# A change to a kernel

A Trainium2 kernel in raw Bass. Each change is traced through the code before it is run; then its result is given, and at the end why.

## The inputs

From the reference program:

~~~python
D_MODEL = 1024
BATCH = 1
SEQ = 256
DEPTH = 1
HEAD_DIM = 64
SCALE = HEAD_DIM ** -0.5
NEG_INF = -1e30
EPS = 1e-6
A_GROUPS = ((128, 1), (512, 4), (2048, 16))
A_HEADS_PER_GROUP = 4
A_HEADS = A_HEADS_PER_GROUP * len(A_GROUPS)
A_WIDTH = A_HEADS * HEAD_DIM
A_OUT = A_HEADS_PER_GROUP * HEAD_DIM
A_BLOCK = max(w // d for w, d in A_GROUPS)
LRU_WIDTH = D_MODEL // 2
LRU_BLOCKS = 8
LRU_BLOCK_DIM = LRU_WIDTH // LRU_BLOCKS
CONV_WIDTH = 4
LRU_C = 8.0
C_HEADS = 8
C_WIDTH = C_HEADS * HEAD_DIM
MOBA_BLOCK = 256
MOBA_TOPK = 3
MOBA_Q_CHUNK = 32
REL_BUCKETS = 32
REL_MAX_DIST = 2048
REL_HEADS = A_HEADS + C_HEADS
FFN_HIDDEN = -(-8 * D_MODEL // (3 * 256)) * 256
IN_SIZES = (A_WIDTH, A_WIDTH, A_WIDTH, LRU_WIDTH, LRU_WIDTH, C_WIDTH, C_WIDTH, C_WIDTH, 3 * D_MODEL)
IN_COLS = sum(IN_SIZES)
DEPTH_2 = 2
ROPE_THETA = 10000.0
Q_BLOCK = 128
A_HEADS_2 = 8
A_KV_HEADS = 2
A_WINDOW = 128
B_HEADS = 4
IDX_HEADS = 4
IDX_DIM = 64
IDX_TOPK_MAX = 256
C_HEADS_2 = 4
C_NOPE = 64
def setup_inputs(seed=0):
    out = dict(first_inputs(seed))
    for name, value in second_inputs(seed + 1).items():
        if name != "x":
            out[name + "_2"] = value
    return out
def setup_inputs(seed=0):
    import zlib
    import numpy as np
    out = dict(_drawn_inputs(seed))
    spreads = {}
    factors = {'lru_ba': 8.0,
     'lru_bx': 6.514,
     'attn_sinks_2': 5.63,
     'c_q_norm_g_2': 4.216,
     'c_kv_norm_g_2': 8.0}
    for name, (base, spread) in spreads.items():
        noise = np.random.default_rng([zlib.crc32(name.encode()), seed]).standard_normal(out[name].shape)
        drawn = base * np.exp(spread * noise) if base else spread * noise
        out[name] = jnp.asarray(drawn.astype(out[name].dtype))
    for name, factor in factors.items():
        out[name] = (out[name] * factor).astype(out[name].dtype)
    return out
~~~

## The kernel

This version passes the check below. Parts that the changes do not touch are left out, as marked.

~~~python
import math
from contextlib import ExitStack
import numpy as np
import concourse.bass as bass
from concourse import mybir
F32 = mybir.dt.float32
F32R = mybir.dt.float32r
ALU = mybir.AluOpType
ACT = mybir.ActivationFunctionType
AX = mybir.AxisListType
P = 128
S = 256
TT = S // P
D = 1024
KD = D // P
NEG = -1e30
SEL = -3e38
HD = 64
A_HEADS, A_GROUPS, A_PER = 12, 3, 4
C_HEADS = 8
# ... lines 21 to 27 left out
SCALE = HD ** -0.5
# ... lines 29 to 39 left out
TW = 2048
# ... lines 41 to 48 left out
T_PA, T_PB, T_PC, T_WO = 31, 32, 34, 36
T_FFN = 40
FFN_E = FFN // 256
T_L = T_FFN + 3 * FFN_E
# ... lines 53 to 85 left out
        order.extend((kind, e, part) for part in range(parts_of(kind, e)))
# ... lines 87 to 111 left out
def moe_tile(l, kind, e, part=0):
# ... lines 113 to 129 left out
        for i, (kind, e, part) in enumerate(RAW_ORDER):
            if kind in "PQ":
                add(i % RAW, 4 if kind == "P" else 2, pair_at, pair_tile(l, kind, e, part))
# ... lines 133 to 149 left out
L_SINGLES = [(7, 512, 0), (9, 768, 1)]
L_SIZES = {J_UQ: 768, J_UKV: 512, J_RT: 128, **{2 * q + half: 4 * L_PAIRS[q][1] for q in range(3) for half in range(2)}}
U_L0, U_PER = 14, 12
MIX_BANK = ((3, 4), (5, 3))
OUT_BANK = (0, 6)
WARM = {0: 2, 1: 3, 9: 1, 10: 1, 11: 1, 12: 2}
def rel_bucket(dist):
    max_exact = REL_BUCKETS // 2
    d = np.maximum(dist, 0)
    df = np.maximum(d, 1).astype(np.float32)
# ... lines 160 to 163 left out
C_FOUR, C_UP, C_SLOT = 1152, 1280, 1408
SLOTS = 3 * P
C_ALL = C_SLOT + SLOTS
# ... lines 167 to 173 left out
    for dim, cc, ss in ((64, C_CC, C_SS), (32, C_CC16, C_SS16)):
# ... lines 175 to 196 left out
def spread(ap, at, n):
    dims = [list(x) for x in ap.ap]
    dims.insert(at, [0, n])
    return bass.AP(ap.tensor, ap.offset, dims)
# ... lines 201 to 207 left out
    def __init__(self, eng, sem, base=0, per=0, turn=0):
        self.eng, self.sem, self.base, self.per, self.turn, self.n = eng, sem, base, per, turn, 0
    def __call__(self, ins, apart=None):
# ... lines 211 to 218 left out
def build(nc, I, out):
    with ExitStack() as ctx:
        def sb(name, shape, dt=F32):
            return ctx.enter_context(nc.sbuf_tensor(name, shape, dt))
        def sem(name):
            return ctx.enter_context(nc.semaphore(name))
        ps = ctx.enter_context(nc.psum_tensor("ps", [P, 8, 512], F32))
# ... lines 226 to 228 left out
        whi = sb("whi", [P, 3, TW], F32R)
        wlo = sb("wlo", [P, 3, TW], F32R)
        act_both = sb("act_both", [P, KD, 2, S], F32R)
        act_hi, act_lo = act_both[:, :, 0, :], act_both[:, :, 1, :]
        mix_hi = sb("mix_hi", [P, 10, S], F32R)
        mix_lo = sb("mix_lo", [P, 10, S], F32R)
        hid_hi, hid_lo = mix_hi[:, 8:10, :], mix_lo[:, 8:10, :]
        hid2_hi, hid2_lo = mix_hi[:, 0:2, :], mix_lo[:, 0:2, :]
        x_tok = sb("x_tok", [P, TT, D])
        cst = sb("cst", [P, C_ALL])
# ... lines 239 to 245 left out
        ident = cst[:, C_ID:C_ID + P]
        def carve(at, *shape):
            n = int(np.prod(shape))
            assert at + n <= arena_w
            v = arena[:, at:at + n]
            if len(shape) == 2:
                return v.rearrange("p (a b) -> p a b", a=shape[0])
            if len(shape) == 3:
                return v.rearrange("p (a b c) -> p a b c", a=shape[0], b=shape[1])
            return v
        R1, R2, R3 = 0, 30 * 256, 50 * 256
# ... lines 257 to 267 left out
        diag2 = carve(R2 + 2048, TT, P)
# ... lines 269 to 356 left out
        pair_silu_at, pair_prod_at = pbuf[:, 0, 512:768], pbuf[:, 1, 512:768]
        relu_t = [pbuf[:, :, :].rearrange("p a b -> p (a b)")[:, 0:1024], pbuf[:, :, :].rearrange("p a b -> p (a b)")[:, 1024:1536]]
# ... lines 359 to 364 stand in the diff
            sm_at[0] += n
            assert sm_at[0] <= 360
# ... lines 367 to 370 left out
        rstd = tiny(2)
# ... lines 372 to 392 left out
        g_col = sb("g_col", [P, 3 * KD])
# ... lines 394 to 397 left out
        bias_dram = nc.dram_tensor("bias_rows", (20, 2 * S), F32, kind="Internal")
        raw_in = [sem(f"raw_in{i}") for i in range(RAW)]
        hi_made, lo_made, tile_used = sem("hi_made"), sem("lo_made"), sem("tile_used")
        ring_free, cols_half, first_rows = sem("ring_free"), sem("cols_half"), sem("first_rows")
        p_read = sem("p_read")
        lay_in, c2_in = sem("lay_in"), sem("c2_in")
        tok_ready = sem("tok_ready")
        tr_full, tr_hi, tr_lo = sem("tr_full"), sem("tr_hi"), sem("tr_lo")
        var_ready, rstd_ready = sem("var_ready"), sem("rstd_ready")
# ... lines 407 to 409 left out
        gate_sum, up_sum = sem("gate_sum"), sem("up_sum")
        pair_silu, pair_prod, pair_turned, pair_hidden, pair_used = (sem("pair_silu"), sem("pair_prod"), sem("pair_turned"),
                                                                     sem("pair_hidden"), sem("pair_used"))
# ... lines 413 to 418 stand in the diff
        prm_full, prm_sb = sem("prm_full"), sem("prm_sb")
        sc_full, l_ready, p_ready, pt_full, pt_ready, pv_full, o_ready = (
# ... lines 421 to 446 left out
        early_out, row_out = sem("early_out"), sem("row_out")
# ... lines 448 to 450 left out
        def apart(eng, semaphore, value):
            if isinstance(value, int):
                eng.wait_ge(semaphore, value)
                return
            with eng.register() as awaited:
# ... lines 456 to 465 stand in the diff
                heads = [g * A_PER + i for g in range(A_GROUPS)]
                w = S if t else P
                return dict(t=t, w=w, n=3, low=[x % 2 for x in heads], joint=True, par=u % 2, slot=u % 4, probs=u % 2 * 768, one_bank=False, scale=SCALE,
# ... lines 469 to 616 left out
                    n = pair_tile(l, "P", x, i)
# ... lines 618 to 652 left out
        def _(pool):
# ... lines 654 to 703 left out
            for l in range(LAYERS):
# ... lines 705 to 751 left out
                pool.wait_ge(ring_free, l * 8 + (N_COL + 8))
# ... lines 753 to 758 left out
        def _(pe):
            link = Chain(pe, pe_seq)
            def tile_ready(c, v=0):
                pe.wait_ge(lo_made, v * 3 + (c + 1))
            def three(o, ah, al, bh, bl, first, last):
                pe.matmul(o, ah, bh, start=first, stop=False)
                pe.matmul(o, ah, bl, start=False, stop=False)
                return pe.matmul(o, al, bh, start=False, stop=last)
            def cols_tile(c, v, bank, n, rows, parts=(0, 1)):
                tile_ready(c, v)
                s = c % 3
                wh = whi[:, s, 0:KD * n].rearrange("p (k c) -> p k c", k=KD)
                wl = wlo[:, s, 0:KD * n].rearrange("p (k c) -> p k c", k=KD)
                for part in parts:
                    m = slice(part * P, (part + 1) * P)
                    for k in range(KD):
                        f, g = k == 0, k == KD - 1
                        if rows:
                            o = ps[:, bank, part * 256:part * 256 + n]
                            last = three(o, act_hi[:, k, m], act_lo[:, k, m], wh[:, k, :], wl[:, k, :], f, g)
                        else:
                            o = ps[:, bank, part * 256:(part + 1) * 256]
# ... lines 781 to 804 stand in the diff
                    for i in range(4):
                        k = 4 * half + i
                        cols = src[:, t, half * 512:half * 512 + 512].rearrange("p (d j) -> p j d", j=4)[:, i, :] if by_four else \
                            src[:, t, k * P:(k + 1) * P]
                        x = pe.transpose(ps[:, first_bank + 2 * t + half, i * P:(i + 1) * P], cols, ident)
                    x.then_inc(tr_full, 1)
            def scores(u, n, lk):
                pe.wait_ge(l_ready, n - 1 if u["one_bank"] else n) if not (isinstance(n, int) and n == 0) else None
# ... lines 813 to 828 left out
            def keep_warm(bank, n, rows=idle_rows):
                for _ in range(n):
                    pe.matmul(ps[:, bank, :].rearrange("p (a b) -> p a b", a=2), rows[:, 0, 0:P], rows, start=True, stop=True)
# ... lines 832 to 860 left out
            pe.transpose(ps[:, 2, 0:KD], g_rows, ident[0:KD, 0:KD]).then_inc(gmix_full, 1)
            keep_warm(3, 6)
            for t in range(TT):
                pe.wait_ge(diag_set, t + 1)
                for k in range(KD):
                    o = ps[:, 4 + k // 2, (k % 2) * S + t * P:(k % 2) * S + (t + 1) * P]
# ... lines 867 to 878 stand in the diff
                wl = wlo[:, c % 3, :].rearrange("p (k c) -> p k c", k=KD)
                for part in parts:
                    m = slice(part * P, (part + 1) * P)
                    for k in range(KD):
                        if k:
                            pe.matmul(ps[:, bank + part, 0:256], wl[:, k, m], act_hi[:, k, :], start=False, stop=False)
                        x = pe.matmul(ps[:, bank + part, :].rearrange("p (a b) -> p a b", a=2), wh[:, k, m], act_both[:, k, :, :],
# ... lines 886 to 893 stand in the diff
                o = ps[:, 0, 0:256]
# ... lines 895 to 913 stand in the diff
                wl = wlo[:, s % 3, :].rearrange("p (k c) -> p k c", k=4)
                m = slice(t * P, (t + 1) * P)
# ... lines 916 to 920 left out
                if t:
                    x.then_inc(tile_used, 1)
            for s in range(N_COL):
# ... lines 924 to 926 left out
                if 9 <= s < 17:
                    pe.wait_ge(ring_free, 9)
# ... lines 929 to 931 left out
                paired = isinstance(COL_TILES[s], tuple)
# ... lines 933 to 939 stand in the diff
                    if COL_TILES[s][1] == 0:
                        pe.wait_ge(ring_free, s)
# ... lines 942 to 973 left out
                if s == 28:
                    pe.wait_ge(o_ready, 14)
                    pe.wait_ge(pt_ready, 14)
                    for q in range(6):
                        src = o_a[:, :, q * P:(q + 1) * P] if q < 2 else o_c[:, :, (q - 2) * P:(q - 1) * P]
# ... lines 979 to 982 left out
            def project(c, bank, kk, k0, t):
                wh = whi[:, c % 3, :].rearrange("p (k c) -> p k c", k=kk)
                wl = wlo[:, c % 3, :].rearrange("p (k c) -> p k c", k=kk)
# ... lines 986 to 999 left out
            pe.wait_ge(ring_free, N_COL - 1)
# ... lines 1001 to 1003 left out
            pe.wait_ge(ring_free, N_COL)
            project(T_PA, 0, 2, 0, 0).then_inc(tile_used, 1)
            pe.wait_ge(hb_lo, 1)
            for j in range(2):
                tile_ready(T_PB + j)
                project(T_PB + j, 4 + 2 * j, 4, 2, 0)
                project(T_PB + j, 5 + 2 * j, 4, 2, 1).then_inc(tile_used, 1)
            pe.wait_ge(p_read, 1)
            for j in range(2):
# ... lines 1013 to 1016 left out
                project(T_PC + j, 2 * j + 1, 4, 6, 1).then_inc(tile_used, 1)
            pe.wait_ge(p_read, 3)
            for j in range(4):
# ... lines 1020 to 1045 stand in the diff
                with pe.Fori(2, count) as e:
                    gate_up(c0 - 1, v0 + e, e)
                    down(c0 + 1, v0 + e, e, False, False)
                down(c0 + 3 * count - 1, v0, count, False, True)
            experts(T_FFN, 0, FFN_E)
            for l in range(LAYERS):
                v = l * (L_TILES // 3)
                lk = link
                def half_columns(q, half, t, each=None, rounded=None, remainders=None):
                    w = L_PAIRS[q][1]
                    n = T_L + 3 * v + 2 * q + half
                    wh, wl = (x[:, n % 3, 0:4 * w].rearrange("p (k c) -> p k c", k=4) for x in (whi, wlo))
                    o, m = ps[:, t, 0:w], slice(t * P, (t + 1) * P)
                    if rounded is None:
                        for i in range(4):
                            k = 4 * half + i
                            if each is not None:
                                each(k)
                            x = three(o, act_hi[:, k, m], act_lo[:, k, m], wh[:, i, :], wl[:, i, :], k == 0, k == KD - 1)
                        return x
                    rounded()
                    for i in range(4):
                        k = 4 * half + i
                        pe.matmul(o, act_hi[:, k, m], wh[:, i, :], start=k == 0, stop=False)
                        pe.matmul(o, act_hi[:, k, m], wl[:, i, :], start=False, stop=False)
                    remainders()
                    for i in range(4):
                        k = 4 * half + i
# ... lines 1074 to 1089 stand in the diff
                    keep_warm(2, 4)
                    turn(x_tok, 0, l * 8 - 4, first_bank=2)
                    for half in range(2):
                        tile_ready(T_L + half, v)
                        for t in range(TT):
# ... lines 1095 to 1097 left out
                            x = half_columns(0, half, t, None, lambda: pe.wait_ge(tr_hi, l * 12 + 2 * t + half - 3),
# ... lines 1099 to 1101 left out
                        x.then_inc(tile_used, 1)
# ... lines 1103 to 1108 left out
                def pairs(c0, n):
# ... lines 1110 to 1112 left out
                def pair_columns(q, half, t):
                    if half == 0:
                        pe.wait_ge(ring_free, l * 8 + (N_COL + 2 * q - 1 + t))
# ... lines 1116 to 1119 left out
                    if t == 1:
                        x.then_inc(tile_used, 1)
                def columns(i):
                    j, c0, bank = L_SINGLES[i]
                    pe.wait_ge(ring_free, l * 8 + (N_COL + 5 + i))
                    cols_tile(T_L + j, v, bank, 256, True)
                def up_queries():
# ... lines 1127 to 1130 left out
                    wh = whi[:, s, 0:768].rearrange("p (k c) -> p k c", k=2)
# ... lines 1132 to 1342 left out
                    n = pair_tile(l, "P", x, i)
# ... lines 1344 to 1459 left out
        def _(act):
# ... lines 1461 to 1469 left out
            def turned_hi(n, dst, first_bank):
                for t in range(TT):
                    for half in range(2):
                        act.wait_ge(tr_full, n * 4 + (2 * t + half + 1))
                        act.activation(dst[:, 4 * half:4 * half + 4, t * P:(t + 1) * P],
                                       ps[:, first_bank + 2 * t + half, :].rearrange("p (k c) -> p k c", k=4), ACT.Copy).then_inc(tr_hi, 1)
# ... lines 1476 to 1489 left out
            def probs_out(u, n):
# ... lines 1491 to 1494 left out
                act.activation(pt[:, 0:m], banks(2, 4)[:, 0:m], ACT.Copy).then_inc(pt_ready, 1)
            act.dma_start(ident, I["shape_consts"][:, 0:P]).then_inc(c_in, 16)
# ... lines 1497 to 1503 left out
            for k in range(KD):
                act.wait_ge(k_full, k // 2 + 1)
                x = act.activation(act_hi[:, k, :], ps[:, 4 + k // 2, (k % 2) * S:(k % 2 + 1) * S], ACT.Copy, scale=g_col[:, k:k + 1])
                if k % 2:
                    x.then_inc(k_hi, 1)
            def sum_squares(nth):
                for t in range(TT):
                    for half in range(2):
# ... lines 1512 to 1523 stand in the diff
                if t:
                    act.wait_ge(tile_used, s + 1)
                else:
                    act.wait_ge(first_rows, HALVES_DONE.index(s) + 1)
                if ct == 6:
                    dst = va[:, t, 0:512]
                elif ct == 17:
                    dst = vc[:, t, :]
                else:
# ... lines 1533 to 1535 left out
                    dst = gates[:, t, c:c + 512]
                act.activation(dst, ps[:, (s - 1 + t) % 2, :], ACT.Sigmoid if ct == 19 + 2 * G_NOW else ACT.Copy).then_inc(ring_free, 1)
            def evac(s):
# ... lines 1539 to 1543 left out
                act.wait_ge(tile_used, s + 1)
                src = ps[:, s % 2, :].rearrange("p (a b) -> p a b", a=2)
                if ct < 3:
                    dst = qa[:, 2 * ct:2 * ct + 2, :]
                elif ct < 6:
                    dst = ka[:, 2 * (ct - 3):2 * (ct - 3) + 2, :]
                elif ct < 9:
                    dst = va[:, :, (ct - 6) * 256:(ct - 5) * 256]
                elif ct < 11:
                    if ct == 9:
                        act.wait_ge(pad_zero, 1)
                        act.wait_ge(k_lo, 4)
                    dst = xbp[:, 2 * (ct - 9):2 * (ct - 9) + 2, 3:3 + S]
                elif ct < 13:
                    dst = gb[:, 2 * (ct - 11):2 * (ct - 11) + 2, :]
                elif ct < 15:
                    dst = qc[:, 2 * (ct - 13):2 * (ct - 13) + 2, :]
                elif ct < 17:
                    dst = kc[:, 2 * (ct - 15):2 * (ct - 15) + 2, :]
                if ct < 3 or 13 <= ct < 15:
                    dst = dst.rearrange("p a (t q) -> p (a t) q", q=P)
                    src = backward(src.rearrange("p a (t q) -> p (a t) q", q=P))
                act.activation(dst, src, ACT.Copy).then_inc(ring_free, 1)
            for s in range(N_COL):
# ... lines 1568 to 1596 left out
                if s == 24:
                    act.wait_ge(gelu_in, 1)
                    act.activation(gelu_t, gelu_t, ACT.Tanh, scale=0.7978845608028654).then_inc(gelu_tanh, 1)
# ... lines 1600 to 1615 left out
                if s in (29, 30):
                    if s == 29:
                        act.wait_ge(ring_free, 29)
# ... lines 1619 to 1622 left out
            act.activation(mix_hi[:, 2:6, :], xc, ACT.Copy).then_inc(hb_hi, 1)
# ... lines 1624 to 1627 left out
            for j in range(2):
                act.wait_ge(merged_turned, j + 1)
                act.activation(act_hi[:, 4 * j:4 * j + 4, :], banks(2 * j, 2 * j + 2).rearrange("p (k s) -> p k s", s=S), ACT.Copy)\
                    .then_inc(m_hi, 1)
            split_hi(T_WO + 2)
# ... lines 1633 to 1644 stand in the diff
                def hidden(e, c, v, dst=hid_hi):
                    act.wait_ge(t_ready, e + 1)
# ... lines 1647 to 1655 stand in the diff
                silu(1, c0 + 2, v0)
                split_hi(c0 + 6, v0)
                def body(e, last):
# ... lines 1659 to 1668 left out
                hidden(count - 1, None, 0, hid2_hi)
            experts(T_FFN, 0, FFN_E)
            for l in range(LAYERS):
# ... lines 1672 to 1680 stand in the diff
                act.dma_start(sinks, rows_of(I["attn_sinks_2"][l])).then_inc(lay_in, 16)
# ... lines 1682 to 1684 left out
                def evac_pair(q, t):
                    if t == 0:
                        act.wait_ge(cols_half, l * 3 + q + 1)
                    else:
                        act.wait_ge(tile_used, l * L_TILES + (T_L + 2 * q + 2))
                    c0, w = L_PAIRS[q]
                    dst, src = h[:, t, c0:c0 + w], ps[:, t, 0:w]
# ... lines 1692 to 1701 stand in the diff
                    for i, (dst, b0, n) in enumerate(pieces):
                        src = banks(bank, bank + 2)[0:k, b0 * P:(b0 + n) * P].rearrange("p (a b) -> p a b", b=S)
                        x = act.activation(dst, src, ACT.Copy)
                    x.then_inc(tb_free, 1)
                def split(j):
                    split_hi(T_L + j, v, L_SIZES.get(j, TW))
# ... lines 1708 to 1713 stand in the diff
                    split(3)
# ... lines 1715 to 1725 left out
                act.wait_ge(ring_free, l * 8 + (N_COL + 3))
# ... lines 1727 to 1732 left out
                act.wait_ge(ring_free, l * 8 + (N_COL + 4))
# ... lines 1734 to 1750 left out
                act.wait_ge(tile_used, l * L_TILES + (T_L + J_UQ + 1))
# ... lines 1752 to 1810 left out
                def silu(p):
                    e = MOE_SEQ[p]
                    for q in range(2 if wide(e) else 1):
                        j = first_product(p) + q
                        if wide(e) and q == 0:
                            act.wait_ge(m_gu, l * 4 + e + 1)
                        else:
                            act.wait_ge(tile_used, moe_used(l, "B", e))
                        act.activation(silu_at[j % 2], ps[:, GU_BANKS[j % 2], 0:256], ACT.Silu).then_inc(m_silu, 1)
# ... lines 1820 to 1825 left out
                    act.wait_ge(pair_used, pair_tile(l, "P", x, 3) + 1)
# ... lines 1827 to 1870 left out
        def _(dve):
            link = Chain(dve, dve_seq)
            def split_lo(c, v=0, n=TW):
                dve.wait_ge(hi_made, v * 3 + (c + 1))
                dve.tensor_tensor(wlo[:, c % 3, 0:n], raw_of(c, v)[:, 0:n], whi[:, c % 3, 0:n].bitcast(F32), ALU.subtract)\
                    .then_inc(lo_made, 1)
# ... lines 1877 to 1896 left out
                lk(dve.scalar_tensor_tensor(out=p, in0=scores_at(u), scalar=u["scale"], in1=u["bias"], op0=ALU.mult, op1=ALU.add))
# ... lines 1898 to 1941 left out
            for s in range(N_COL):
# ... lines 1943 to 2001 left out
                if s == 29:
# ... lines 2003 to 2008 left out
                    for b in range(3):
                        a = (0, 6, 8)[b]
                        dve.wait_ge(ot_hi, b + 1)
                        dve.tensor_tensor(mix_lo[:, a:a + 2, :].rearrange("p a (t q) -> p (a t) q", q=P),
                                          backward(ps[:, (2, 3, 6)[b], :].rearrange("p (a q) -> p a q", q=P)),
                                          mix_hi[:, a:a + 2, :].bitcast(F32).rearrange("p a (t q) -> p (a t) q", q=P),
                                          ALU.subtract).then_inc(ot_lo, 1)
# ... lines 2016 to 2018 left out
            dve.tensor_tensor(mix_lo[:, 2:6, :], xc, mix_hi[:, 2:6, :].bitcast(F32), ALU.subtract).then_inc(hb_lo, 1)
            split_lo(T_PA + 2)
            tmp = carve(R3, TT, 512)
            dve.wait_ge(tile_used, T_PA + 1)
            dve.wait_ge(g_sig, 2)
            dve.wait_ge(ring_free, N_COL)
# ... lines 2025 to 2027 left out
            for i, (c, b0) in enumerate(((T_PB, 4), (T_PB + 1, 6), (T_PC, 0), (T_PC + 1, 2))):
                split_lo(T_PB + 2 + i)
                dve.wait_ge(tile_used, c + 1)
# ... lines 2031 to 2038 left out
                else:
                    ins.then_inc(m_ready, 1)
# ... lines 2041 to 2079 stand in the diff
                                             ps[:, bank:bank + 2, :].rearrange("p a (s b) -> p a b s", s=2), AX.X, ALU.add)
                def gate(e, c, v):
                    dve.wait_ge(tile_used, v * 3 + (c + 1))
# ... lines 2083 to 2088 stand in the diff
                        dve.wait_ge(t_ready, e)
                    sum_of(f_up, 2).then_inc(up_sum, 1)
                    if not (isinstance(e, int) and e == 0):
# ... lines 2092 to 2094 left out
                    dve.tensor_tensor(f_t, f_up, f_silu, ALU.mult).then_inc(t_ready, 1)
                def hidden(e, hi=hid_hi, lo=hid_lo):
# ... lines 2097 to 2108 stand in the diff
                def body(e, last):
# ... lines 2110 to 2115 stand in the diff
                        split_lo(c0 + 3, v0 + e)
                with dve.Fori(2, count - 1) as e:
                    body(e, False)
                body(count - 1, True)
# ... lines 2120 to 2130 stand in the diff
                def split(j):
                    split_lo(T_L + j, v, L_SIZES.get(j, TW))
                def idx_rope(t):
                    dve.wait_ge(ring_free, l * 8 + (N_COL + 1 + t))
# ... lines 2135 to 2143 left out
                dve.wait_ge(c2_in, 16)
# ... lines 2145 to 2153 left out
                dve.wait_ge(ring_free, l * 8 + (N_COL + 2))
# ... lines 2155 to 2166 left out
                def strike_out(r):
                    for o, w in ((0, S), (S, P)):
                        src = score if r == 0 else pick
# ... lines 2170 to 2432 left out
~~~

## The check

Each version is built for the chip and then run in the instruction-level simulator with its race detector on. The run must end, and the outputs must be finite and agree with the reference within bounds. A version can fail by a data race, a semaphore race, a deadlock, NaN or inf, wrong values, a read of memory that it has not written, or a refusal by the build. The simulator fills memory that was never written with NaN and refuses most reads of bytes that still belong to an earlier tile. The race detector takes semaphore waits and drains, with what follows from them, as order. Queue order serves between TensorE's matmuls and transposes, except in the row-tile case below; on another engine it does not order a compute instruction's write after an earlier compute instruction's read, whatever the distance. It also counts as data races, when nothing orders them, two engines on one PSUM bank and 32-partition quadrant, reads included; two matmuls from different row tiles of one tiling mode into one bank and quadrant; and two Pool instructions in which different Q7 cores both read or both write the same 16 partitions, the cores being counted from each operand's start partition. A wait on an engine's compute instruction covers its earlier compute instructions. Most reads of SBUF or PSUM bytes last written under another tensor's name are refused, padding included.

## Change 1, to the kernel above

~~~diff
--- before.py
+++ after.py
@@ -359,6 +359,7 @@
         f_silu = carve(R1, 512)
         f_t = carve(R1 + 512, 512)
         f_gate, f_up = carve(R1 + 1024, 512), carve(R1 + 1536, 512)
+        rstd_rows = carve(R1 + 2048, S)
         sm_at = [0]
         def tiny(n):
             v = small[:, sm_at[0]:sm_at[0] + n]
@@ -413,6 +414,8 @@
         gmix_in, gmix_full, gmix_col, sq_sum, warm_rows, diag_set = (sem("gmix_in"), sem("gmix_full"), sem("gmix_col"), sem("sq_sum"),
                                                                      sem("warm_rows"), sem("diag_set"))
         k_full, k_hi, k_lo, x_added, gcol2 = sem("k_full"), sem("k_hi"), sem("k_lo"), sem("x_added"), sem("gcol2")
+        early_full, early_hi, early_lo = sem("early_full"), sem("early_hi"), sem("early_lo")
+        rows_full, rows_set, gate_ready = sem("rows_full"), sem("rows_set"), sem("gate_ready")
         bd_zero, pad_zero = sem("bd_zero"), sem("pad_zero")
         mhalf_set = sem("mhalf_set")
         ext_full, ext_sb, ext_out, bias_in = sem("ext_full"), sem("ext_sb"), sem("ext_out"), sem("bias_in")
@@ -456,10 +459,8 @@
                 eng.reg_mov(awaited, value)
                 eng.wait_ge(c_in, 16)
                 eng.wait_ge(semaphore, awaited)
-        def turned_at(k, m, apart):
-            if apart and m.start:
-                return ps[:, 6 + k // 4, (k % 4) * P:(k % 4 + 1) * P]
-            return ps[:, 2 + k // 2, (k % 2) * S + m.start:(k % 2) * S + m.stop]
+        def early_at(t, k):
+            return ps[:, 2 + 4 * t + k // 4, (k % 4) * P:(k % 4 + 1) * P]
         def unit_first(u):
             if u < 8:
                 i, t = u // 2, 1 - u % 2
@@ -781,24 +782,39 @@
                             last = three(o, wh[:, k, m], wl[:, k, m], act_hi[:, k, :], act_lo[:, k, :], f, g)
                 if parts[-1] == 1:
                     last.then_inc(tile_used, 1)
-            def down_tile(c, v, hi, lo, first, last):
+            def down_tile(c, v, hi, lo, first, last=0):
                 tile_ready(c, v)
                 s = c % 3
                 wh = whi[:, s, :].rearrange("p (k c) -> p k c", k=2)
                 wl = wlo[:, s, :].rearrange("p (k c) -> p k c", k=2)
-                for t in range(TT):
-                    for half in range(2):
-                        for k in range(2):
-                            m, n = slice(t * P, (t + 1) * P), slice(half * 512, half * 512 + 512)
-                            o = ps[:, 4 + 2 * t + half, :]
-                            f, g = first and k == 0, last and k == 1
-                            a, b, cc, d = hi[:, k, m], lo[:, k, m], wh[:, k, n], wl[:, k, n]
-                            pe.matmul(o, a, cc, start=f, stop=False)
-                            pe.matmul(o, a, d, start=False, stop=False)
-                            x = pe.matmul(o, b, cc, start=False, stop=g)
-                        if last and not (t and half):
-                            x.then_inc(early_out, 1)
-                x.then_inc(tile_used, 1)
+                def rows(t, half, ks=(0, 1)):
+                    m, n = slice(t * P, (t + 1) * P), slice(half * 512, half * 512 + 512)
+                    for k in ks:
+                        x = three(ps[:, 4 + 2 * t + half, :], hi[:, k, m], lo[:, k, m], wh[:, k, n], wl[:, k, n],
+                                  first and k == 0, last > 0 and k == 1)
+                    return x
+                if not last:
+                    for t in range(TT):
+                        for half in range(2):
+                            x = rows(t, half)
+                    x.then_inc(tile_used, 1)
+                    return
+                rows(0, 0).then_inc(early_out, 1)
+                rows(0, 1).then_inc(early_out, 1)
+                turn_early(last, 0, 0)
+                rows(1, 0).then_inc(early_out, 1)
+                turn_early(last, 0, 1)
+                if last == 1:
+                    rows(1, 1, (0,))
+                    turn_early(last, 1, 0)
+                    rows(1, 1, (1,)).then_inc(tile_used, 1)
+                else:
+                    rows(1, 1).then_inc(tile_used, 1)
+            def turn_early(nth, t, half):
+                pe.wait_ge(x_added, 4 * nth - 4 + 2 * t + half + 1)
+                for k in range(4 * half, 4 * half + 4):
+                    x = pe.transpose(early_at(t, k), x_tok[:, t, k * P:(k + 1) * P], ident)
+                x.then_inc(early_full, 1)
             def turn(src, t, before, by_four=False, first_bank=0, halves=(0, 1)):
                 for half in halves:
                     pe.wait_ge(tok_ready, before + 2 * t + half + 1)
@@ -867,12 +883,6 @@
                     x = pe.matmul(o, x_tok[:, t, k * P:(k + 1) * P], diag[:, t, :], start=True, stop=True)
                     if t == TT - 1 and k % 2:
                         x.then_inc(k_full, 1)
-            def turn_scaled(t, apart, signal):
-                for k in range(KD):
-                    o = turned_at(k, slice(t * P, (t + 1) * P), apart)
-                    x = pe.matmul(o, x_tok[:, t, k * P:(k + 1) * P], diag2[:, t, :], start=True, stop=True)
-                    if signal and k % (4 if apart and t else 2) == (3 if apart and t else 1):
-                        x.then_inc(k_full, 1)
             def both_tile(c, v, bank, parts=(0, 1)):
                 tile_ready(c, v)
                 wh = whi[:, c % 3, :].rearrange("p (k c) -> p k c", k=KD)
@@ -886,8 +896,9 @@
                                       start=k == 0, stop=k == KD - 1)
                         if not k:
                             pe.matmul(ps[:, bank + part, 0:256], wl[:, k, m], act_hi[:, k, :], start=False, stop=False)
-                x.then_inc(tile_used, 1)
-            def first_tile(c, pairs, apart):
+                if parts[-1] == 1:
+                    x.then_inc(tile_used, 1)
+            def first_tile(c):
                 wh = whi[:, c % 3, :].rearrange("p (k c) -> p k c", k=KD)
                 wl = wlo[:, c % 3, :].rearrange("p (k c) -> p k c", k=KD)
                 m = slice(0, P)
@@ -895,19 +906,45 @@
                 pe.wait_ge(hi_made, c + 1)
                 for k in range(KD):
                     if k % 2 == 0:
-                        pe.wait_ge(k_hi, pairs + k // 2 + 1)
+                        pe.wait_ge(k_hi, k // 2 + 1)
                     pe.matmul(o, wh[:, k, m], act_hi[:, k, :], start=k == 0, stop=False)
                 pe.wait_ge(lo_made, c + 1)
                 for k in range(KD):
-                    pe.matmul(o, wl[:, k, m], act_hi[:, k, :], start=False, stop=apart and k == KD - 1)
+                    pe.matmul(o, wl[:, k, m], act_hi[:, k, :], start=False, stop=False)
                 for k in range(KD):
                     if k % 2 == 0:
-                        pe.wait_ge(k_lo, pairs + k // 2 + 1)
-                    pe.matmul(ps[:, 0, 256:512] if apart else o, wh[:, k, m], act_lo[:, k, :], start=apart and k == 0, stop=k == KD - 1)
-                if apart:
-                    both_tile(c, 0, 0, (1,))
-                else:
-                    cols_tile(c, 0, 0, 256, False, (1,))
+                        pe.wait_ge(k_lo, k // 2 + 1)
+                    pe.matmul(o, wh[:, k, m], act_lo[:, k, :], start=False, stop=k == KD - 1)
+                cols_tile(c, 0, 0, 256, False, (1,))
+            def first_gate(c):
+                wh = whi[:, c % 3, :].rearrange("p (k c) -> p k c", k=KD)
+                wl = wlo[:, c % 3, :].rearrange("p (k c) -> p k c", k=KD)
+                pe.wait_ge(lo_made, c + 1)
+                def rounded(part):
+                    m = slice(part * P, (part + 1) * P)
+                    for k in range(4):
+                        if part == 0:
+                            pe.wait_ge(early_hi, KD + k + 1)
+                        pe.matmul(ps[:, part, 0:256], wh[:, k, m], act_hi[:, k, :], start=k == 0, stop=False)
+                        pe.matmul(ps[:, part, 0:256], wl[:, k, m], act_hi[:, k, :], start=False, stop=False)
+                rounded(0)
+                turn_early(1, 1, 1)
+                rounded(1)
+                for part in range(2):
+                    m = slice(part * P, (part + 1) * P)
+                    for k in range(4):
+                        if part == 0:
+                            pe.wait_ge(early_lo, KD + k + 1)
+                        pe.matmul(ps[:, part, 256:512], wh[:, k, m], act_lo[:, k, :], start=k == 0, stop=False)
+                for part in range(2):
+                    m = slice(part * P, (part + 1) * P)
+                    for k in range(4, KD):
+                        if part == 0:
+                            pe.wait_ge(early_lo, KD + k + 1)
+                        pe.matmul(ps[:, part, 0:256], wl[:, k, m], act_hi[:, k, :], start=False, stop=False)
+                        x = pe.matmul(ps[:, part, :].rearrange("p (a b) -> p a b", a=2), wh[:, k, m], act_both[:, k, :, :],
+                                      start=False, stop=k == KD - 1)
+                x.then_inc(tile_used, 1)
             def rows_half(s, t):
                 half = COL_TILES[s][1]
                 wh = whi[:, s % 3, :].rearrange("p (k c) -> p k c", k=4)
@@ -933,7 +970,7 @@
                 if s >= 2 and not (paired and COL_TILES[s][1]):
                     pe.wait_ge(ring_free, s - 1)
                 if s == 0:
-                    first_tile(0, 0, False)
+                    first_tile(0)
                 elif paired:
                     tile_ready(s)
                     rows_half(s, 0)
@@ -1020,26 +1057,26 @@
                 if j == 1:
                     turn_merged(1)
                 pe.wait_ge(m_lo, j // 2 + 1)
-                down_tile(T_WO + j, 0, act_hi[:, 2 * j:2 * j + 2, :], act_lo[:, 2 * j:2 * j + 2, :], j == 0, j == 3)
-            for t in range(TT):
-                if t == 0:
-                    keep_warm(0, 6, mix_hi[:, 0:2, :])
-                pe.wait_ge(diag_set, TT + t + 1)
-                turn_scaled(t, False, t == 1)
+                down_tile(T_WO + j, 0, act_hi[:, 2 * j:2 * j + 2, :], act_lo[:, 2 * j:2 * j + 2, :], j == 0, 1 if j == 3 else 0)
             def experts(c0, v0, count):
                 def gate_up(c, v, e):
-                    first = isinstance(e, int) and e == 0
-                    if first:
-                        first_tile(c, 4, True)
+                    if isinstance(e, int) and e == 0:
+                        first_gate(c)
+                        both_tile(c + 1, v, 2, (0,))
+                        pe.wait_ge(c2_in, 16)
+                        for t in range(TT):
+                            pe.wait_ge(diag_set, TT + t + 1)
+                            x = pe.matmul(ps[:, 4, t * P:(t + 1) * P], cst[:, C_FOUR:C_FOUR + P], diag2[:, t, :], start=True, stop=True)
+                        x.then_inc(rows_full, 1)
+                        both_tile(c + 1, v, 2, (1,))
                     else:
                         pe.wait_ge(gate_sum, e)
                         both_tile(c, v, 0)
-                    if not first:
                         pe.wait_ge(up_sum, e)
-                    both_tile(c + 1, v, 2)
+                        both_tile(c + 1, v, 2)
                 def down(c, v, e, first, last):
                     pe.wait_ge(hid_l, e)
-                    down_tile(c, v, hid2_hi if last else hid_hi, hid2_lo if last else hid_lo, first, last)
+                    down_tile(c, v, hid2_hi if last else hid_hi, hid2_lo if last else hid_lo, first, 2 if last else 0)
                 gate_up(c0, v0, 0)
                 gate_up(c0 - 1, v0 + 1, 1)
                 down(c0 + 1, v0 + 1, 1, True, False)
@@ -1074,16 +1111,15 @@
                         x = pe.matmul(o, act_lo[:, k, m], wh[:, i, :], start=False, stop=k == KD - 1)
                     return x
                 if l == 0:
-                    keep_warm(0, 6)
-                    for t in range(TT):
-                        pe.wait_ge(diag_set, 2 * TT + t + 1)
-                        turn_scaled(t, True, True)
                     for t in range(TT):
                         for half in range(2):
                             tile_ready(T_L + half)
-                            x = half_columns(0, half, t, lambda k: pe.wait_ge(k_lo, 8 + 4 * t + k // 2 + 1))
+                            x = half_columns(0, half, t, lambda k: pe.wait_ge(early_lo, 2 * KD + KD * t + k + 1))
                             if t:
                                 x.then_inc(tile_used, 1)
+                            elif half == 0:
+                                turn_early(2, 1, 0)
+                                turn_early(2, 1, 1)
                         if t == 0:
                             x.then_inc(cols_half, 1)
                 else:
@@ -1512,12 +1548,12 @@
                         act.wait_ge(x_added, 4 * nth - 4 + 2 * t + half + 1)
                         act.activation(squared[2 * t + half], x_tok[:, t, half * 512:half * 512 + 512], ACT.Square,
                                        accum_out=squares[:, 2 * t + half:2 * t + half + 1]).then_inc(sq_sum, 1)
-            def scaled_hi(g0, pairs, m, apart=False):
-                for k in range(KD):
-                    act.wait_ge(k_full, pairs + k // (4 if apart and m.start else 2) + 1)
-                    x = act.activation(act_hi[:, k, m], turned_at(k, m, apart), ACT.Copy, scale=g_col[:, g0 + k:g0 + k + 1])
-                    if k % 2:
-                        x.then_inc(k_hi, 1)
+            def early_rounded(nth, t):
+                for half in range(2):
+                    act.wait_ge(early_full, 4 * nth - 4 + 2 * t + half + 1)
+                    for k in range(4 * half, 4 * half + 4):
+                        act.activation(act_hi[:, k, t * P:(t + 1) * P], early_at(t, k), ACT.Copy,
+                                       scale=g_col[:, nth * KD + k:nth * KD + k + 1]).then_inc(early_hi, 1)
             split_hi(1)
             def evac_rows(s, t):
                 ct = COL_TILES[s][0]
@@ -1633,12 +1669,13 @@
             split_hi(T_WO + 3)
             split_hi(T_FFN)
             split_hi(T_FFN + 1)
+            act.wait_ge(gcol2, 1)
+            early_rounded(1, 0)
+            early_rounded(1, 1)
             sum_squares(1)
-            act.wait_ge(gcol2, 1)
-            scaled_hi(KD, 4, slice(0, S))
             def experts(c0, v0, count):
                 def silu(e, c, v):
-                    act.wait_ge(gate_sum, e + 1)
+                    act.wait_ge(gate_ready, e + 1)
                     if not (isinstance(e, int) and e == 0):
                         act.wait_ge(t_ready, e)
                     act.activation(f_silu, f_gate, ACT.Silu).then_inc(silu_done, 1)
@@ -1647,9 +1684,9 @@
                     if c is not None:
                         act.wait_ge(tile_used, v * 3 + (c + 1))
                     act.activation(dst, f_t.rearrange("p (a b) -> p a b", a=2), ACT.Copy).then_inc(hid_h, 1)
-                silu(0, c0, v0)
                 split_hi(c0 + 2, v0)
                 split_hi(c0 + 3, v0)
+                silu(0, c0, v0)
                 hidden(0, None, 0)
                 split_hi(c0 + 4, v0)
                 split_hi(c0 + 5, v0)
@@ -1672,9 +1709,9 @@
                 v = l * (L_TILES // 3)
                 if l == 0:
                     split_hi(T_L + 1)
+                    early_rounded(2, 0)
                     sum_squares(2)
-                    for t in range(TT):
-                        scaled_hi(2 * KD, 8 + 4 * t, slice(t * P, (t + 1) * P), True)
+                    early_rounded(2, 1)
                 else:
                     turned_hi(l * 3 - 1, act_hi, 2)
                     act.wait_ge(tok_ready, l * 8)
@@ -1692,10 +1729,15 @@
                     if c0 < AK:
                         dst = dst.rearrange("p (j b d) -> p b j d", b=2, d=HD)
                         src = src.rearrange("p (b j d) -> p b j d", b=2, d=HD)
-                    act.activation(dst, src, ACT.Copy).then_inc(ring_free, 1)
+                    act.activation(dst, src, ACT.Copy, scale=rstd[:, t:t + 1] if l == 0 else 1.0).then_inc(ring_free, 1)
                 def evac_single(i):
                     j, c0, bank = L_SINGLES[i]
                     act.wait_ge(tile_used, l * L_TILES + (T_L + j + 1))
+                    if l == 0:
+                        for t in range(TT):
+                            x = act.activation(h[:, t, c0:c0 + 256], ps[:, bank, t * 256:t * 256 + 256], ACT.Copy, scale=rstd[:, t:t + 1])
+                        x.then_inc(ring_free, 1)
+                        return
                     act.activation(h[:, :, c0:c0 + 256], ps[:, bank, :].rearrange("p (a b) -> p a b", a=2), ACT.Copy).then_inc(ring_free, 1)
                 def block_out(b, pieces, bank=2, k=P):
                     act.wait_ge(tb_full, l * 10 + (b + 1))
@@ -1708,6 +1750,7 @@
                 one = lambda x: x.rearrange("p (a b) -> p a b", a=1)
                 split(2)
                 if l == 0:
+                    act.wait_ge(rstd_ready, 6)
                     evac_pair(0, 0)
                     split(3)
                 else:
@@ -2041,39 +2084,45 @@
                     dve.wait_ge(m_hi, half + 1)
                     dve.tensor_tensor(act_lo[:, 4 * half:4 * half + 4, :], banks(2 * half, 2 * half + 2).rearrange("p (k s) -> p k s", s=S),
                                       act_hi[:, 4 * half:4 * half + 4, :].bitcast(F32), ALU.subtract).then_inc(m_lo, 1)
-            for n in range(T_WO + 2, T_FFN + 2):
+            for n in range(T_WO + 2, T_FFN + 1):
                 split_lo(n)
-            def add_and_factor(used, nth):
+            def early_sums(used, nth, rest):
                 def add(t, half):
                     dve.wait_ge(*((tile_used, used) if t and half else (early_out, 3 * nth - 2 + 2 * t + half)))
                     x = x_tok[:, t, half_of(half)]
-                    dve.tensor_tensor(x, x, ps[:, 4 + 2 * t + half, :], ALU.add).then_inc(x_added, 1)
+                    o = ps[:, 4 + 2 * t + half, :]
+                    if nth == 1:
+                        dve.tensor_tensor(x, x, o, ALU.add).then_inc(x_added, 1)
+                    else:
+                        dve.scalar_tensor_tensor(out=x, in0=o, scalar=rstd[:, t:t + 1], in1=x, op0=ALU.mult, op1=ALU.add).then_inc(x_added, 1)
+                def remainders(t, half):
+                    for k in range(4 * half, 4 * half + 4):
+                        dve.wait_ge(early_hi, 2 * KD * (nth - 1) + KD * t + k + 1)
+                        m = slice(t * P, (t + 1) * P)
+                        dve.scalar_tensor_tensor(out=act_lo[:, k, m], in0=early_at(t, k), scalar=g_col[:, nth * KD + k:nth * KD + k + 1],
+                                                 in1=act_hi[:, k, m].bitcast(F32), op0=ALU.mult, op1=ALU.subtract).then_inc(early_lo, 1)
                 def mean_square(t):
                     dve.wait_ge(sq_sum, 4 * nth - 2 + 2 * t + 2)
                     link(dve.tensor_tensor(var[:, t:t + 1], squares[:, 2 * t:2 * t + 1], squares[:, 2 * t + 1:2 * t + 2], ALU.add))
                     dve.tensor_scalar(var[:, t:t + 1], var[:, t:t + 1], 1.0 / D, EPS_RMS, ALU.mult, ALU.add).then_inc(var_ready, 1)
-                def diagonal(t):
-                    dve.wait_ge(rstd_ready, 2 * nth + t + 1)
-                    dve.tensor_scalar(diag2[:, t, :], ident, rstd[:, t:t + 1], None, ALU.mult).then_inc(diag_set, 1)
                 add(0, 0)
                 add(0, 1)
+                remainders(0, 0)
                 add(1, 0)
-                mean_square(0)
+                remainders(0, 1)
                 add(1, 1)
-                diagonal(0)
-                mean_square(1)
-                return diagonal
-            def scaled_lo(g0, pairs, m, apart=False):
-                for k in range(KD):
-                    dve.wait_ge(k_hi, pairs + (k // 4 * 2 + 2 if apart and m.start else k // 2 + 1))
-                    x = dve.scalar_tensor_tensor(out=act_lo[:, k, m], in0=turned_at(k, m, apart),
-                                                 scalar=g_col[:, g0 + k:g0 + k + 1], in1=act_hi[:, k, m].bitcast(F32),
-                                                 op0=ALU.mult, op1=ALU.subtract)
-                    if k % 2:
-                        x.then_inc(k_lo, 1)
+                if nth == 2:
+                    rest()
+                    for t in range(TT):
+                        mean_square(t)
+                for half in range(2):
+                    remainders(1, half)
+                if nth == 1:
+                    rest()
+                    for t in range(TT):
+                        mean_square(t)
             dve.wait_ge(gcol2, 1)
-            add_and_factor(T_FFN, 1)(1)
-            scaled_lo(KD, 4, slice(0, S))
+            early_sums(T_FFN, 1, lambda: split_lo(T_FFN + 1))
             def experts(c0, v0, count):
                 def sum_of(dst, bank):
                     return dve.tensor_reduce(dst.rearrange("p (a b) -> p a b", a=2),
@@ -2083,6 +2132,10 @@
                     if not (isinstance(e, int) and e == 0):
                         dve.wait_ge(silu_done, e)
                     sum_of(f_gate, 0).then_inc(gate_sum, 1)
+                def normed(e):
+                    dve.wait_ge(gate_sum, e + 1)
+                    g = f_gate.rearrange("p (a b) -> p a b", a=2)
+                    dve.tensor_tensor(g, g, spread(rstd_rows, 1, 2), ALU.mult).then_inc(gate_ready, 1)
                 def product(e, c, v):
                     dve.wait_ge(tile_used, v * 3 + (c + 1))
                     if not (isinstance(e, int) and e == 0):
@@ -2097,12 +2150,20 @@
                     dve.wait_ge(hid_h, e + 1)
                     dve.tensor_tensor(lo, f_t.rearrange("p (a b) -> p a b", a=2), hi.bitcast(F32), ALU.subtract).then_inc(hid_l, 1)
                 gate(0, c0, v0)
+                for t in range(TT):
+                    dve.wait_ge(rstd_ready, TT + t + 1)
+                    dve.tensor_scalar(diag2[:, t, :], ident, rstd[:, t:t + 1], 0.25, ALU.mult, ALU.mult).then_inc(diag_set, 1)
                 split_lo(c0 + 2, v0)
+                dve.wait_ge(rows_full, 1)
+                dve.tensor_copy(rstd_rows, ps[:, 4, 0:S]).then_inc(rows_set, 1)
+                dve.wait_ge(rows_set, 1)
+                normed(0)
                 product(0, c0 + 1, v0)
                 split_lo(c0 + 3, v0)
                 hidden(0)
                 split_lo(c0 + 4, v0)
                 gate(1, c0 + 2, v0)
+                normed(1)
                 split_lo(c0 + 5, v0)
                 product(1, c0 + 3, v0)
                 split_lo(c0 + 6, v0)
@@ -2110,6 +2171,7 @@
                     hidden(e - 1)
                     split_lo(c0 + 1, v0 + e)
                     gate(e, c0 - 1, v0 + e)
+                    normed(e)
                     split_lo(c0 + 2, v0 + e)
                     product(e, c0, v0 + e)
                     if not last:
@@ -2120,11 +2182,7 @@
                 split_lo(T_L)
                 hidden(count - 1, hid2_hi, hid2_lo)
             experts(T_FFN, 0, FFN_E)
-            split_lo(T_L + 1)
-            diagonal = add_and_factor(T_L, 2)
-            diagonal(1)
-            scaled_lo(2 * KD, 8, slice(0, P), True)
-            scaled_lo(2 * KD, 12, slice(P, S), True)
+            early_sums(T_L, 2, lambda: split_lo(T_L + 1))
             def layer(l, last):
                 v = l * (L_TILES // 3)
                 lk = link
~~~

### Trace

1. The hunks, in order.
- `rstd_rows`: 256 floats of `arena` at `R1 + 2048`.
- Six new semaphores.
- `turned_at` becomes `early_at(t, k)`: banks 2 and 3 for t=0, 6 and 7 for t=1, four 128-column blocks a bank.
- `down_tile`: `last` is 0, 1 or 2; `turn_early` transposes `x_tok` between the groups in banks 4 to 7, waits on `x_added`, raises `early_full`.
- `turn_scaled` is removed.
- `both_tile` raises `tile_used` only after part 1; `first_tile` loses `apart`; `first_gate` is new, on banks 0 and 1.
- The `first_tile(0)` call.
- `gate_up` for e=0: `first_gate`, then a matmul into bank 4 raising `rows_full`.
- Layer 0 on TensorE waits on `early_lo` and calls `turn_early(2, 1, ·)`.
- ScalarE: `early_rounded` replaces `scaled_hi`; `silu` waits on `gate_ready` and moves later; the evacuations take `scale=rstd`; a wait `rstd_ready` 6.
- VectorE: `early_sums` (`add`, `remainders`, `mean_square`) replaces `add_and_factor` and `scaled_lo`; `normed` and the `rstd_rows` copy are new, and the `diag2` build moves into `experts` with a factor 0.25.

2. Do the early transposes of nth=1 land in a bank still in use? `turn_early(1,0,0)` and `(1,0,1)` write banks 2 and 3, last read through `banks(2 * half, 2 * half + 2)` for `m_hi` and `m_lo`. At j=3 TensorE has passed `pe.wait_ge(m_lo, j // 2 + 1)` with value 2, and that VectorE read waited on `m_hi` 2. `turn_early(1,1,0)` writes bank 6 after `x_added` ≥ 3, raised by `add(1, 0)`, the reader of bank 6. `turn_early(1,1,1)` writes bank 7 after `x_added` ≥ 4, raised by `add(1, 1)`. The open group of `rows(1, 1, ·)` is in bank 7 while the interposed transposes go to bank 6, so its bits survive. All four banks are free when written.

3. Does `early_rounded(1, t)` overwrite `act_hi` while `down_tile` at j=3 reads `act_hi[:, 6:8, :]`? For t=0, k=4..7 wait on `early_full` 2, raised after `rows(0,0)` and `rows(0,1)`; the remaining rows read columns 128:256 only. For t=1, k=4..7 wait on `early_full` 4, raised inside `first_gate` after `rows(1, 1, (1,))`. `remainders` writes `act_lo` behind `early_hi`, which follows the same waits. Nothing collides here.

4. Do ScalarE and VectorE share a bank during the split? ScalarE, `early_rounded(1, 0)`, half 0: one wait `early_full` ≥ 1, then four activations reading `ps[:, 2, 0:128]`, `128:256`, `256:384`, `384:512`, each with `.then_inc(early_hi, 1)`, giving 1, 2, 3, 4. VectorE, `remainders(0, 0)`: `dve.wait_ge(early_hi, 2 * KD * (nth - 1) + KD * t + k + 1)`, which is 1 for k=0, then a read of `early_at(0, 0)`, bank 2, all 128 partitions.
The wait for 1 covers only ScalarE's k=0. ScalarE's reads for k=1, 2, 3 wait on nothing from VectorE. VectorE's earlier waits on ScalarE (`hi_made` in `split_lo(T_FFN)`, `m_hi`) name instructions before `early_rounded`; `early_out` 1 and 2 come from matmuls that precede the transposes. So VectorE's k=0 read and ScalarE's k=1 read of bank 2 are unordered, as are k=1 against 2 and 3, and k=2 against 3.
The removed `scaled_lo` carried the guard: it waited on `k_hi` at `k // 2 + 1` for two blocks a bank and at `k // 4 * 2 + 2` for four, each time after ScalarE's last read of the bank. The Trainium skill, "PSUM — Partial Sum Buffer", states that two engines on one bank and quadrant collide even read against read and at disjoint columns, and the check counts that pair as a data race. The same pattern repeats in banks 3, 6 and 7 and for nth=2. This is a data race fixed by the wait values.

5. `first_gate`, bank 0. `rounded(0)` accumulates k=0..3 into `ps[:, 0, 0:256]` from `start=k == 0`. Then `pe.matmul(ps[:, part, 256:512], wh[:, k, m], act_lo[:, k, :], start=k == 0, stop=False)` sets the first flag again in the same bank. By the Trainium skill, "PSUM — Partial Sum Buffer", that clears the written-bits of the whole bank, and the next unflagged matmul overwrites. At k=4, `pe.matmul(ps[:, part, 0:256], wl[:, k, m], act_hi[:, k, :], start=False, ...)` therefore replaces the partial sum of k=0..3. Bank 1 suffers the same. The old `apart` path started columns 256:512 only after 0:256 was complete. On a chip, expert 0's gate would lose half its contraction, a fault arising after step 4.

6. Can the new waits form a cycle for nth=1? `turn_early(1,1,0)` needs `x_added` 3; `add(1, 0)` follows `remainders(0, 0)`, which needs `early_hi` 4, so `early_full` 1, already raised, and ScalarE past `split_hi(T_FFN + 1)`. Tile 41 takes slot 2, last held by tile 38, finished before tile 39. The body of `split_hi` is left out. `first_gate` needs `lo_made` 41, from the shortened loop, then `early_hi` 9..12 and `early_lo` 9..16; `early_lo` 9 follows `add(1, 1)`, which needs `tile_used` 40, raised before `first_gate`. `both_tile(41, …)` needs `lo_made` 42 from `rest()`, right after `remainders(1, 1)`. Every wait has its increment upstream.

7. The bank 4 matmul and `rstd_rows`. Bank 4's reader `add(0, 0)` is covered by `x_added`. `diag_set` 3 and 4 come from the new `tensor_scalar` after `rstd_ready` 3 and 4; the producer of `rstd` and the contents of `C_FOUR` are left out. The copy waits on `rows_full`, and `dve.wait_ge(rows_set, 1)` orders `normed(0)` after it. The first `down` rewrites bank 4 after `hid_l` 1, a later VectorE instruction. Bank 2 is reused by `both_tile(c + 1, v, 2, (0,))` after `early_lo` 16, which covers both readers. The earlier users of `R1 + 2048` are left out.

8. `normed(e)` waits on `gate_sum` e+1, its own engine's write of `f_gate`; `silu` waits on `gate_ready` e+1; the next `gate` waits on `silu_done`. The up product stays unscaled, and `add` for nth=2 multiplies the summed output by `rstd[:, t:t + 1]`, which is the same per-token factor. Those reads precede `mean_square`, whose `var_ready` is a later VectorE increment. The algebra holds.

9. nth=2 and layer 0. Banks 2 and 3 are released by `hid_l` of the last expert. `half_columns` waits on `early_lo` 17..24 for t=0 and 25..32 for t=1, matching `remainders`. `turn_early(2,1,·)` needs `x_added` 7 and 8, reachable from `early_full` 5 and 6 and `tile_used` `T_L`. `sum_squares(2)` needs only `x_added` and precedes `early_rounded(2, 1)`, so `mean_square` at `sq_sum` 8 and 10 waits without a cycle. `act.wait_ge(rstd_ready, 6)` precedes every scaled evacuation. `scale` as an SBUF pointer on a Copy is already the form used with `g_col`, an operand ACTIVATE accepts.

10. Two faults stand. The unordered ScalarE and VectorE reads of bank 2 in step 4 follow from the wait values on every schedule and are met at the first `remainders(0, 0)`, before `first_gate`. The lost partial sum of step 5 comes later. The forecast is a failure by a PSUM bank data race between `early_rounded` and `remainders`.

Verdict before the run: it fails with a data race (chance of passing: 2 in 100).

### Result

The version failed with a data race.

~~~text
PsumBankConflict: PSUM bank conflict (core 0): DVE READ(ps) and the earlier Activation READ(ps) both use PSUM bank 2, partitions 0-31, and nothing orders them: the earlier instruction is Activation instruction #149 and engine DVE is only synchronized with Activation instructions through #146.
Prior Instruction I-7192 : ACT Activation out=[dt.float32r@act_both_set+1536:[[4096, 128], [1, 128]]] in=[dt.float32@ps_set+1408:[[4096, 128], [1, 128]], 0, dt.float32@g_col_set+11:[[24, 128], [1, 1]], 0] func=ActivationFunctionType.Copy  update:S[early_hi]++1
Current Instruction I-8573 : DVE TensorScalarPtr wait:S[early_hi]>=1 out=[dt.float32r@act_both_set+256:[[4096, 128], [1, 128]]] in=[dt.float32@ps_set+1024:[[4096, 128], [1, 128]], dt.float32@g_col_set+8:[[24, 128], [1, 1]], dt.float32@act_both_set:[[4096, 128], [1, 128]]] op0=AluOpType.mult reverse0=False op1=AluOpType.subtract reverse1=False apply_transpose=False is_tensor_scalar_addr=False is_scalar_tensor_tensor=True is_tensor_tensor_scan=False negate_second_output=False  update:S[early_lo]++1
~~~

## Trying a fix

Step 4 found it: VectorE's `early_hi>=1` read at ps+1024 reaches Activation #146 only, while #149 (ps+1408, k=3) shares bank 2. The repair waits for each half's fourth `early_hi`. Step 5's slip is mended too: `256:512` must continue without a second start.

~~~diff
--- before.py
+++ after.py
@@ -936,5 +936,5 @@
                         if part == 0:
                             pe.wait_ge(early_lo, KD + k + 1)
-                        pe.matmul(ps[:, part, 256:512], wh[:, k, m], act_lo[:, k, :], start=k == 0, stop=False)
+                        pe.matmul(ps[:, part, 256:512], wh[:, k, m], act_lo[:, k, :], start=False, stop=False)
                 for part in range(2):
                     m = slice(part * P, (part + 1) * P)
@@ -2098,5 +2098,5 @@
                 def remainders(t, half):
                     for k in range(4 * half, 4 * half + 4):
-                        dve.wait_ge(early_hi, 2 * KD * (nth - 1) + KD * t + k + 1)
+                        dve.wait_ge(early_hi, 2 * KD * (nth - 1) + KD * t + 4 * half + 4)
                         m = slice(t * P, (t + 1) * P)
                         dve.scalar_tensor_tensor(out=act_lo[:, k, m], in0=early_at(t, k), scalar=g_col[:, nth * KD + k:nth * KD + k + 1],
~~~

Waits of 4, 8, 12 and 16, then 20 to 32, put VectorE after ScalarE's last read of each bank. Each needs no wait beyond those that the half's first `early_hi` needed, its own half's `early_full` among them, raised upstream, so no cycle appears. In `first_gate`, `rounded` clears the whole bank, so columns 256:512 overwrite once and then accumulate while 0:256 keeps its sum. The remaining risks are the contents of `C_FOUR`, the earlier users of `R1 + 2048` and consumers in left-out lines. Chance of passing: 82 in 100.

The patched version passed the check.

The run bears out both edits together, for the simulator check; the patched version was not run on a chip. It cures the bank race, with every change of the version kept. What it gives up is VectorE's overlap with ScalarE inside a half: k=0 now waits for the half's fourth block. The flag edit was not tested alone.

## Why change 1 failed

The rule, from the message and the Trainium skill, "PSUM — Partial Sum Buffer": two engines on one bank and quadrant must be ordered, reads and disjoint columns included. The removed `scaled_lo` kept it, since the `k_hi` value it waited for was reached only after ScalarE's last read of the bank.

On a chip, that page reports `PSUM_COLLISION`, status 1004 and wrong read data where such reads overlap; not run for this kernel.

The trace in hindsight. Step 4 decided it, and it holds: the order it found missing is the one the message names, at the first `remainders(0, 0)`. The message names k=3, covered by its words "reads for k=1, 2, 3 wait on nothing from VectorE". No run shows the lost partial sum of step 5: the first run ended at the race, and the patched version changes that flag. Step 6 rested on the left-out `split_hi`, step 7 on the left-out producer of `rstd`, `C_FOUR` and earlier users of `R1 + 2048`. The patched version keeps those lines, which settles these doubts and step 8's algebra for the simulator check alone.

To carry over. When a change packs several blocks into one PSUM bank and a second engine waits on a per-block count, check every pair of their accesses to one bank and 32-partition quadrant, not merely those to the same block. Either the wait value covers the first engine's accesses there, or the accesses it does not cover wait in turn for the second engine's.
